# A change to a kernel

A Trainium2 kernel in Tile for eight cores. Each change is traced through the code before it is run; then its result is given, and at the end why.

## The inputs

From the reference program:

~~~python
D_MODEL = 1024
BATCH = 1
SEQ = 1024
DEPTH = 1
D_A = 512
D_B = 512
N_HEADS = 8
HEAD_DIM = 64
D_C = N_HEADS * HEAD_DIM
CONV_WIDTH = 31
CHUNK = 128
N_GROUPS_B = 4
GROUP_DIM_B = D_B // N_GROUPS_B
Q_BLOCK = 128
N_BRANCHES = 3
EPS = 1e-6
SPLIT_SIZES = (N_BRANCHES * D_MODEL, 2 * D_A, D_A, 2 * D_B, D_B, D_C, D_C, D_C, D_C, N_HEADS)
N_IN = N_BRANCHES * D_MODEL + 3 * D_A + 3 * D_B + 4 * D_C + N_HEADS
kernel_name = "hybrid_gated_conformer_gmlp_fox"
_first_inputs = setup_float32
_narrow_inputs = setup_float32
~~~

The reference program's inputs, by name, type and shape, before any split over the cores:

~~~text
x: bfloat16 [1, 1024, 1024]
norm_g: bfloat16 [1, 1024]
w_in: bfloat16 [1, 1024, 8200]
b_gate: bfloat16 [1, 3072]
conv_w: bfloat16 [1, 31, 512]
conv_b: bfloat16 [1, 512]
conv_norm_g: bfloat16 [1, 512]
conv_norm_b: bfloat16 [1, 512]
w_a: bfloat16 [1, 512, 1024]
gmlp_norm_g: bfloat16 [1, 512]
w_s: bfloat16 [1, 4, 128, 128]
b_s: bfloat16 [1, 4, 128]
w_b: bfloat16 [1, 512, 1024]
q_norm_g: bfloat16 [1, 64]
k_norm_g: bfloat16 [1, 64]
b_f: bfloat16 [1, 8]
w_c: bfloat16 [1, 512, 1024]
w_out: bfloat16 [1, 1024, 1024]
~~~

## The kernel

This version passes the check below.

~~~python
import numpy as np
import ml_dtypes
import concourse.bass as bass
import concourse.tile as tile
from concourse import mybir
from concourse.libnrt import (
    PhysicalAddress,
    get_dma_mask_from_physical,
    logical_to_physical_core_id,
)
BF = mybir.dt.bfloat16
F32 = mybir.dt.float32
I32 = mybir.dt.int32
ALU = mybir.AluOpType
ACTF = mybir.ActivationFunctionType
AX = mybir.AxisListType
EPS = 1e-6
NEG = -1e30
ALL = ("core_a", "core_b", "hbm")
GROUPS = [list(range(8))]
LNEXP = "natural_log_exp_and_others"
EXPTANH = "exp_and_others"
_W = dict(I4=32, J0=36, J1=36, J2=36, J3=36, D4=4, D12=4, MS=128, MT=128, TRI=128, BLK=128, IND=4, UP=64)
_OFF = {}
_o = 0
for _n, _w in _W.items():
    _OFF[_n] = _o
    _o += _w
C_END = _o
C_SPLIT = _OFF["MS"]
def input_shard_spec():
    return {
        "x": (None, ALL, None),
        "conv_w": (None, None, ALL),
        "conv_b": (None, ALL),
        "conv_norm_g": (None, ALL),
        "conv_norm_b": (None, ALL),
        "gmlp_norm_g": (None, ALL),
        "w_a": (None, None, ALL),
        "w_b": (None, None, ALL),
        "w_c": (None, None, ALL),
        "w_s": (None, ("core_a", "core_b"), None, None),
        "b_s": (None, ("core_a", "core_b"), None),
        "b_f": (None, ALL),
    }
def _constants():
    c = np.zeros((128, C_END), np.float32)
    p = np.arange(128)[:, None]
    f = np.arange(128)[None, :]
    def put(n, a):
        c[:, _OFF[n]:_OFF[n] + _W[n]] = a
    put("MS", np.where(f > p, NEG, 0.0))
    put("MT", np.where(f < p, NEG, 0.0))
    put("TRI", p <= f)
    put("BLK", (p // 64 == f // 64) / 64.0)
    put("I4", (p % 32) == np.arange(32)[None, :])
    sh = np.arange(36)[None, :] // 4
    po = np.arange(36)[None, :] % 4
    for pi in range(4):
        put("J%d" % pi, 0.5 * (p == 30 - 4 * sh + pi - po) * (p <= 30))
    put("IND", (p // 32) == np.arange(4)[None, :])
    put("D4", (p < 4) * (p == np.arange(4)[None, :]))
    put("D12", (p < 12) * (p // 3 == np.arange(4)[None, :]))
    a = np.arange(8)
    put("UP", np.broadcast_to((a[None, :] < a[:, None]).reshape(1, 64), (128, 64)))
    return c.astype(ml_dtypes.bfloat16)
class _InOrder:
    def __init__(self, tc, eng):
        self._tc, self._eng, self._last = tc, eng, None
    def chain(self, ins):
        if self._last is not None:
            self._tc.add_manual_dep(
                ins, self._last.name,
                mybir.DependencyInfo(mybir.DependencyClass.NoSync, mybir.DependencyReason.SCHED_ONLY),
                reason="engine order")
        self._last = ins
    def __getattr__(self, name):
        fn = getattr(self._eng, name)
        def call(*a, **k):
            r = fn(*a, **k)
            self.chain(r.ins)
            return r
        return call
def _sync(tc, later, earlier, why):
    tc.add_manual_dep(
        later.ins, earlier.ins.name,
        mybir.DependencyInfo(mybir.DependencyClass.Sync, mybir.DependencyReason.DATA),
        reason=why,
    )
def kernel(tc, ins, outs):
    with tc.sbuf_pool(name="sb", bufs=1) as sb, tc.psum_pool(name="pw", bufs=4) as pw, \
            tc.psum_pool(name="pn", bufs=4) as pn:
        _body(tc, ins, outs, sb, pw, pn)
def _body(tc, ins, outs, sb, pw, pn):
    nc = tc.nc
    V, S, G, T, SP = (_InOrder(tc, e) for e in (nc.vector, nc.scalar, nc.gpsimd, nc.tensor, nc.sync))
    out = outs[0]
    w_in = ins["w_in"][0]
    def st(name, shape, dt=BF):
        return sb.tile(shape, dt, name=name, tag=name)
    def psw():
        return pw.tile([128, 512], F32, name="psw", tag="psw")
    def psn():
        return pn.tile([128, 512], F32, name="psn", tag="psn")
    mm = T.matmul
    xs = st("xs", [128, 1024])
    S.dma_start(out=xs[:, 0:512], in_=ins["x"][0, :, 0:512])
    S.dma_start(out=xs[:, 512:1024], in_=ins["x"][0, :, 512:1024])
    pid = nc.sync.partition_id()
    idt = st("idt", [128, 128])
    V.memset(idt[:], 0.0)
    G.affine_select(out=idt[:], in_=idt[:], compare_op=ALU.not_equal, fill=1.0, base=0, pattern=[[-1, 128]], channel_multiplier=1)
    ident = idt[:]
    ngr = st("ngr", [8, 128])
    S.dma_start(out=ngr[:], in_=ins["norm_g"][0].rearrange("(k p) -> k p", p=128))
    S.preload_act_table_set(LNEXP)
    def wload(dst, off, n):
        return SP.dma_start(
            out=dst, in_=w_in[:, bass.ds(off + pid * n, n)].rearrange("(k p) c -> p k c", p=128))
    def sec(s):
        return 3072 + 512 * s
    U_, G_, ZA, UB, VB, ZB, Q_, K_, VV, CZ = range(10)
    w_qk = st("w_qk", [128, 8, 128])
    w_vv = st("w_vv", [128, 8, 129])
    w_ug = st("w_ug", [128, 8, 128])
    w_zz = st("w_zz", [128, 8, 128])
    w_uc = st("w_uc", [128, 8, 128])
    w_g = st("w_g", [128, 8, 3, 128])
    wload(w_ug[:, :, 0:64], sec(U_), 64)
    wload(w_ug[:, :, 64:128], sec(G_), 64)
    wfr = st("wfr", [128, 8])
    SP.dma_start(out=wfr[:], in_=w_in[bass.ds(pid * 128, 128), 8192:8200])
    wload(w_vv[:, :, 0:64], sec(VB), 64)
    wload(w_vv[:, :, 64:128], sec(VV), 64)
    cst = st("cst", [128, C_END])
    consts = nc.inline_tensor(_constants(), name="consts")
    def C(n, rows=slice(0, 128)):
        return cst[rows, _OFF[n]:_OFF[n] + _W[n]]
    par = st("par", [128, 12])
    for i, n in enumerate(("conv_b", "conv_norm_g", "conv_norm_b")):
        for g in range(2):
            SP.dma_start(out=par[:, 2 * i + g:2 * i + g + 1], in_=ins[n][0:1, 32 * g:32 * g + 32].to_broadcast([4, 32]))
    SP.dma_start(out=par[:, 6:7], in_=ins["gmlp_norm_g"][0:1, :].to_broadcast([2, 64]))
    SP.dma_start(out=par[0:64, 7:8], in_=ins["q_norm_g"][0].rearrange("(c u) -> c u", u=1))
    SP.dma_start(out=par[64:128, 7:8], in_=ins["k_norm_g"][0].rearrange("(c u) -> c u", u=1))
    SP.dma_start(out=par[:, 8:9], in_=ins["b_f"][0:1, :].to_broadcast([128, 1]))
    SP.dma_start(out=par[:, 9:12], in_=ins["b_gate"][0].rearrange("(g c p) -> g c p", g=3, p=128)[
        :, bass.ds(pid, 1), :].rearrange("g c p -> p (g c)"))
    hT = st("hT", [128, 8, 1024])
    wfT = st("wfT", [128, 8, 1])
    vall = st("vall", [128, 8, 8], F32)
    call = st("call", [128, 8, 16], F32)
    exA = [st("exA%d" % c, [128, 8, 256]) for c in range(2)]
    exB = [st("exB%d" % c, [128, 8, 256]) for c in range(2)]
    exC = [st("exC%d" % c, [128, 8, 256]) for c in range(2)]
    mr = [st("mr%d" % i, [128, 8, n]) for i, n in enumerate((64, 32, 32))]
    ev = [st("ev%d" % o, [128, 8, 256]) for o in range(4)]
    warm = st("warm", [128, 512])
    V.memset(warm[:], 0.0)
    ones = st("ones", [128, 128])
    V.memset(ones[:], 1.0)
    qx = st("qx", [128, 1024])
    kx = st("kx", [128, 1024])
    V.memset(qx[64:96, :], 0.0)
    V.memset(qx[64:76, :], 1.0)
    epsc = st("epsc", [128, 1], F32)
    V.memset(epsc[:], EPS)
    mhalf = st("mhalf", [128, 8], F32)
    V.memset(mhalf[:], -0.5)
    shared = [hT[:], wfT[:], vall[:], call[:], ] + [t[:] for t in exA + exB + exC + mr + ev]
    with tc.collective(replica_groups=GROUPS, shared_outs=shared, sems=23) as cc:
        sem = list(cc.sems)
        nsem = [0]
        def new_sem():
            nsem[0] += 1
            return sem[nsem[0] - 1]
        class Batch:
            def __init__(self):
                self.sem, self.inc, self.acq = new_sem(), 0, []
            def send(self, dst, src, acq, **kw):
                self.inc += cc.remote_dma_broadcast_einops(dst, src, remote_sem=self.sem, **kw)
                self.acq.append(acq)
                trig = cc.last_trigger
                G.chain(trig.ins)
                return trig
            def done(self):
                cc.wait_inc(self.sem, self.inc, acquire=self.acq)
        def send(dst, src, acq, **kw):
            b = Batch()
            trig = b.send(dst, src, acq, **kw)
            b.done()
            return trig
        wps = psn()
        def warmup(n, wps=wps):
            for _ in range(n):
                mm(wps[:], lhsT=warm[:, 0:128], rhs=warm[:], start=True, stop=True)
        warmup(5)
        ssa = st("ssa", [128, 3], F32)
        junk = st("junk", [128, 1024])
        V.tensor_tensor_reduce(out=junk[:, 0:512], in0=xs[:, 0:512], in1=xs[:, 0:512], scale=1.0 / 1024,
                               scalar=EPS, op0=ALU.mult, op1=ALU.add, accum_out=ssa[:, 1:2])
        S.activation(out=junk[:, 704:1024], in_=xs[:, 704:1024], func=ACTF.Square, accum_out=ssa[:, 0:1])
        V.tensor_tensor_reduce(out=junk[:, 512:704], in0=xs[:, 512:704], in1=xs[:, 512:704], scale=1.0 / 1024,
                               scalar=ssa[:, 1:2], op0=ALU.mult, op1=ALU.add, accum_out=ssa[:, 2:3])
        rl = st("rl", [128, 1], F32)
        rx = st("rx", [128, 1])
        ng = st("ng", [128, 8], F32)
        tps = [psw(), psw()]
        ngp = psn()
        for k in range(8):
            mm(tps[k // 4][:, (k % 4) * 128:(k % 4) * 128 + 128], lhsT=xs[:, k * 128:(k + 1) * 128], rhs=ident, start=True, stop=True)
            if k == 1:
                mm(ngp[:, 0:8], lhsT=ngr[:], rhs=idt[0:8, 0:8], start=True, stop=True)
        xT = st("xT", [128, 1024])
        V.tensor_copy(xT[:, 0:256], tps[0][:, 0:256])
        V.tensor_copy(ng[:], ngp[:, 0:8])
        S.activation(out=rl[:], in_=ssa[:, 0:1], func=ACTF.Ln, scale=1.0 / 1024, bias=ssa[:, 2:3])
        S.activation(out=rx[:], in_=rl[:], func=ACTF.Exp, scale=-0.5)
        S.activation(out=xT[:, 256:512], in_=tps[0][:, 256:512], func=ACTF.Copy)
        S.activation(out=xT[:, 512:1024], in_=tps[1][:], func=ACTF.Copy)
        S.preload_act_table_set(EXPTANH)
        hTl = st("hTl", [128, 8, 128])
        rxb = psn()
        mm(rxb[:, 0:128], lhsT=rx[:].to_broadcast([128, 128]), rhs=ident, start=True, stop=True)
        trig = []
        send(wfT[:], wfr[:].unsqueeze(2), wfT[:], rearrange="R p S t -> S p R t")
        S.activation(out=w_vv[:, :, 128:129], in_=wfT[:], func=ACTF.Copy)
        def scaled(k, lo, hi):
            V.scalar_tensor_tensor(out=hTl[:, k, lo:hi], in0=xT[:, k * 128 + lo:k * 128 + hi], scalar=ng[:, k:k + 1],
                                   in1=rxb[:, lo:hi], op0=ALU.mult, op1=ALU.mult)
        for h in range(2):
            scaled(0, 64 * h, 64 * h + 64)
            bt = Batch()
            at = hT[:, 0, :].rearrange("p (r h t) -> p h r t", r=8, h=2)[:, h]
            trig.append(bt.send(at, hTl[:, 0, 64 * h:64 * h + 64], at, repeat="R p t -> S p R t"))
            bt.done()
        for k in range(1, 8):
            scaled(k, 0, 128)
            if k != 7:
                bt = Batch()
            trig.append(bt.send(hT[:, k, :].rearrange("p (r t) -> p r t", r=8), hTl[:, k, :], hT[:, k, :],
                                repeat="R p t -> S p R t"))
            if k != 6:
                bt.done()
        warmup(2)
        d = SP.dma_start(out=cst[:, 0:C_SPLIT], in_=consts[:, 0:C_SPLIT])
        _sync(tc, d, trig[5], "behind the gather of h")
        cw = st("cw", [31, 64])
        SP.dma_start(out=cw[:], in_=ins["conv_w"][0])
        wsr = st("wsr", [128, 128])
        SP.dma_start(out=wsr[:], in_=ins["w_s"][0, 0])
        wload(w_qk[:, :, 0:64], sec(Q_), 64)
        wload(w_qk[:, :, 64:128], sec(K_), 64)
        SP.dma_start(out=cst[:, C_SPLIT:], in_=consts[:, C_SPLIT:])
        bsb = st("bsb", [128, 128])
        SP.dma_start(out=bsb[:], in_=ins["b_s"][0].to_broadcast([128, 128]))
        wload(w_uc[:, :, 0:64], sec(UB), 64)
        wload(w_uc[:, :, 64:128], sec(CZ), 64)
        wload(w_zz[:, :, 0:64], sec(ZA), 64)
        wload(w_zz[:, :, 64:128], sec(ZB), 64)
        wload(w_g[:, :, 0, :], 0, 128)
        u_ps, g_ps = psw(), psw()
        vv_ps = [psn(), psn(), psw()]
        def by_phase(p, w, k, hs=(None,)):
            for hf_ in hs:
                for g in range(2):
                    for ph in range(4):
                        o = p[32 * ph:32 * ph + 32, 256 * g:256 * g + 256]
                        i_ = hT[:, k, ph:1024:4]
                        if hf_ is not None:
                            o, i_ = (v.rearrange("p (r h q) -> p h r q", r=8, h=2)[:, hf_] for v in (o, i_))
                        mm(o, lhsT=w[:, k, 32 * g:32 * g + 32], rhs=i_,
                           start=(k == 0 and g == 0 and not hf_), stop=(k == 7 and g == 1))
        def by_half(p, w, k):
            for h in range(2):
                mm(p[64 * h:64 * h + 64, :], lhsT=w[:, k, :], rhs=hT[:, k, h * 512:(h + 1) * 512],
                   start=(k == 0), stop=(k == 7))
        def first_ug(ks):
            for k in ks:
                for hs in (((0,), (1,)) if k == 0 else ((None,),)):
                    by_phase(g_ps, w_ug[:, :, 64:128], k, hs)
                    by_phase(u_ps, w_ug[:, :, 0:64], k, hs)
        def first_vv(ks):
            for k in ks:
                for t in range(8):
                    mm(vv_ps[t // 3][:, (t % 3) * 129:(t % 3) * 129 + 129], lhsT=hT[:, k, t * 128:(t + 1) * 128],
                       rhs=w_vv[:, k, :], start=(k == 0 and t % 3 == 0), stop=(k == 7 and t in (2, 5, 7)))
        first_ug((0,))
        first_vv((0, 1))
        first_ug((1, 2))
        first_vv((2, 3))
        first_ug((3, 4))
        first_vv((4, 5, 6, 7))
        prm = psn()
        mm(prm[:, 128:256], lhsT=wsr[:], rhs=ident, start=True, stop=True)
        for pi in range(4):
            for g in range(2):
                mm(prm[32 * pi:32 * pi + 32, 36 * g:36 * g + 36], lhsT=cw[:, 32 * g:32 * g + 32],
                   rhs=C("J%d" % pi, slice(0, 31)), start=True, stop=True)
        cwt = st("cwt", [128, 72])
        V.tensor_copy(cwt[:], prm[:, 0:72])
        wsT = st("wsT", [128, 128])
        pf = st("pf", [128, 12], F32)
        V.tensor_copy(pf[:], par[:])
        hf = st("hf", [128, 12], F32)
        V.tensor_scalar(out=hf[:], in0=pf[:], scalar1=0.5, scalar2=None, op0=ALU.mult)
        hq = st("hq", [128, 1], F32)
        V.tensor_scalar(out=hq[:], in0=pf[:, 7:8], scalar1=0.125, scalar2=None, op0=ALU.mult)
        gng = pf[:, 6:7]
        d12 = st("d12", [12, 4], F32)
        G.tensor_copy(d12[:], C("D12", slice(0, 12)))
        dg = st("dg", [128, 72, 32])
        G.tensor_tensor(out=dg[:], in0=cwt[:].unsqueeze(2).to_broadcast([128, 72, 32]),
                        in1=C("I4").unsqueeze(1).to_broadcast([128, 72, 32]), op=ALU.mult)
        app = st("app", [128, 2, 264])
        G.memset(app[:, :, 0:8], 0.0)
        vx = st("vx", [128, 8, 65])
        G.memset(vx[:, :, 64:65], 1.0)
        G.memset(kx[64:96, :], 0.0)
        G.memset(kx[96:100, :], 1.0)
        msw = st("msw", [128, 512])
        G.memset(msw[:, 0:512], 0.0)
        G.tensor_copy(msw[:, 384:512], C("MS"))
        first_ug((5, 6, 7))
        vb = st("vb", [128, 8, 64])
        vsq = st("vsq", [128, 8, 64], F32)
        fx = st("fx", [128, 8], F32)
        pvs = []
        for b in range(3):
            n = 3 if b < 2 else 2
            pvs.append((vv_ps[b][:, 0:n * 129].rearrange("p (t c) -> p t c", c=129), slice(3 * b, 3 * b + n)))
        for pv, tt in pvs:
            V.tensor_scalar(out=fx[:, tt], in0=pv[:, :, 128], scalar1=pf[:, 8:9], scalar2=None, op0=ALU.add)
        fa = st("fa", [128, 8], F32)
        fe = st("fe", [128, 8], F32)
        fl = st("fl", [128, 8], F32)
        V.scalar_tensor_tensor(out=fa[:], in0=fx[:], scalar=-1.0, in1=fx[:], op0=ALU.mult, op1=ALU.max)
        tg = st("tg", [128, 2, 256])
        S.activation(out=tg[:], in_=g_ps[:].rearrange("p (g q) -> p g q", g=2), func=ACTF.Tanh, scale=0.5)
        V.scalar_tensor_tensor(out=app[:, :, 8:264], in0=tg[:], scalar=1.0, in1=u_ps[:].rearrange("p (g q) -> p g q", g=2),
                               op0=ALU.add, op1=ALU.mult)
        S.preload_act_table_set(LNEXP)
        S.activation(out=fe[:], in_=fa[:], func=ACTF.Exp, scale=-1.0)
        S.activation(out=fl[:], in_=fe[:], func=ACTF.Ln, bias=1.0)
        for pv, tt in pvs:
            V.tensor_copy(vb[:, tt, :], pv[:, :, 0:64])
        for pv, tt in pvs:
            S.activation(out=vsq[:, tt, :], in_=pv[:, :, 0:64], func=ACTF.Square)
        l2 = st("l2", [128, 2, 8], F32)
        lr = st("lr", [128, 2, 8], F32)
        l3 = st("l3", [128, 3, 2, 8])
        lfm = st("lfm", [128, 8, 8], F32)
        V.scalar_tensor_tensor(out=l2[:, 0, :], in0=fx[:], scalar=0.0, in1=fl[:], op0=ALU.min, op1=ALU.subtract)
        V.tensor_tensor(out=lfm[:], in0=l2[:, 0, :].unsqueeze(1).to_broadcast([128, 8, 8]),
                        in1=C("UP").rearrange("p (j i) -> p j i", i=8), op=ALU.mult)
        V.tensor_reduce(out=l2[:, 1, :], in_=lfm[:], axis=AX.X, op=ALU.add)
        V.tensor_copy(l3[:, 0], l2[:])
        V.tensor_tensor(out=lr[:], in0=l2[:], in1=l3[:, 0], op=ALU.subtract)
        V.tensor_copy(l3[:, 1], lr[:])
        V.tensor_tensor(out=l3[:, 2], in0=lr[:], in1=l3[:, 1], op=ALU.subtract)
        V.tensor_tensor(out=wsT[:], in0=prm[:, 128:256], in1=C("TRI"), op=ALU.mult)
        vst = st("vst", [128, 8], F32)
        V.tensor_reduce(out=vst[:], in_=vsq[:], axis=AX.X, op=ALU.add)
        tv = send(vall[:], vst[:], vall[:], repeat="R p f -> S p R f")
        for pv, tt in pvs:
            S.activation(out=vx[:, tt, 0:64], in_=pv[:, :, 64:128], func=ACTF.Copy)
        qk_ps = [psw(), psw()]
        for h in range(2):
            for k in range(8):
                mm(qk_ps[h][:], lhsT=w_qk[:, k, :], rhs=hT[:, k, h * 512:(h + 1) * 512], start=(k == 0), stop=(k == 7))
        sqk = st("sqk", [128, 1024])
        rqk = st("rqk", [128, 1024], F32)
        for h in range(2):
            S.activation(out=sqk[:, h * 512:(h + 1) * 512], in_=qk_ps[h][:], func=ACTF.Square)
        cps2 = psn()
        def conv(ss):
            for i in ss:
                g, s = divmod(i, 9)
                mm(cps2[:, 256 * g:256 * g + 256], lhsT=dg[:, 36 * g + 4 * s:36 * g + 4 * s + 4, :].rearrange("p j c -> p (j c)"),
                   rhs=app[:, g, 8 - s:264 - s], start=(s == 0), stop=(s == 8))
        conv(range(0, 6))
        cps = psn()
        for i in range(3):
            mm(cps[:, 0:8], lhsT=C("TRI"), rhs=l3[:, i, 0, :], start=(i == 0), stop=False)
        for i in range(3):
            mm(cps[:, 0:8], lhsT=ones[:], rhs=l3[:, i, 1, :], start=False, stop=(i == 2))
        ssp = [psn(), psn()]
        conv(range(6, 9))
        mm(ssp[0][:], lhsT=C("BLK"), rhs=sqk[:, 0:512], start=True, stop=True)
        conv(range(9, 12))
        mm(ssp[1][:], lhsT=C("BLK"), rhs=sqk[:, 512:1024], start=True, stop=True)
        for h in range(2):
            S.activation(out=rqk[:, h * 512:(h + 1) * 512], in_=ssp[h][:], func=ACTF.Ln, bias=epsc[:])
            S.activation(out=rqk[:, h * 512:(h + 1) * 512], in_=rqk[:, h * 512:(h + 1) * 512], func=ACTF.Exp, scale=-0.5)
        cd = st("cd", [128, 8, 3])
        c2 = st("c2", [128, 8], F32)
        V.tensor_scalar(out=cd[:, :, 0], in0=cps[:, 0:8], scalar1=-1.0, scalar2=None, op0=ALU.mult)
        V.scalar_tensor_tensor(out=c2[:], in0=cps[:, 0:8], scalar=-1.0, in1=cd[:, :, 0], op0=ALU.mult, op1=ALU.subtract)
        V.tensor_copy(cd[:, :, 1], c2[:])
        V.tensor_tensor(out=cd[:, :, 2], in0=c2[:], in1=cd[:, :, 1], op=ALU.subtract)
        cdp = [cps[0:12, 128 + 128 * h:256 + 128 * h] for h in range(2)]
        for h in range(2):
            mm(cdp[h], lhsT=cd[:, 4 * h:4 * h + 4, :].rearrange("p j s -> p (j s)"), rhs=ident, start=True, stop=True)
        conv(range(12, 18))
        V.tensor_tensor(out=kx[64:76, 0:512].rearrange("p (j q) -> p j q", j=4),
                        in0=cdp[0].unsqueeze(1).to_broadcast([12, 4, 128]),
                        in1=C("D12", slice(0, 12)).unsqueeze(2).to_broadcast([12, 4, 128]), op=ALU.mult)
        for h in range(2):
            r = slice(h * 512, (h + 1) * 512)
            V.scalar_tensor_tensor(out=qx[0:64, r], in0=qk_ps[h][0:64, :], scalar=hq[0:64, 0:1],
                                   in1=rqk[0:64, r], op0=ALU.mult, op1=ALU.mult)
            V.scalar_tensor_tensor(out=kx[0:64, r], in0=qk_ps[h][64:128, :], scalar=pf[64:128, 7:8],
                                   in1=rqk[64:128, r], op0=ALU.mult, op1=ALU.mult)
        csb = st("csb", [128, 2, 256])
        csq = st("csq", [128, 2, 256])
        for g in range(2):
            S.activation(out=csb[:, g, :], in_=cps2[:, 256 * g:256 * g + 256], func=ACTF.Identity, bias=pf[:, g:g + 1])
        for j in range(4):
            S.activation(out=kx[64:76, 512 + j * 128:512 + (j + 1) * 128], in_=cdp[1], func=ACTF.Copy,
                         scale=d12[:, j:j + 1])
        S.preload_act_table_set(EXPTANH)
        rv = st("rv", [128, 8], F32)
        rvi = st("rvi", [128, 8], F32)
        vh = st("vh", [128, 4, 2, 64])
        def tree8(E, name, src, n):
            t4 = st(name + "4", [128, 4, n], F32)
            t2 = st(name + "2", [128, 2, n], F32)
            t1 = st(name + "1", [128, n], F32)
            E.tensor_tensor(out=t4[:], in0=src[:, 0:4, :], in1=src[:, 4:8, :], op=ALU.add)
            E.tensor_tensor(out=t2[:], in0=t4[:, 0:2, :], in1=t4[:, 2:4, :], op=ALU.add)
            E.tensor_tensor(out=t1[:], in0=t2[:, 0, :], in1=t2[:, 1, :], op=ALU.add)
            return t1
        rvs = tree8(G, "rvs", vall, 8)
        G.tensor_scalar(out=rv[:], in0=rvs[:], scalar1=1.0 / 512, scalar2=EPS, op0=ALU.mult, op1=ALU.add)
        G.tensor_tensor(out=rvi[:], in0=rv[:], in1=mhalf[:], op=ALU.pow)
        for h in range(2):
            G.tensor_tensor(out=vh[:, :, h, :], in0=vb[:, 4 * h:4 * h + 4, :],
                            in1=rvi[:, 4 * h:4 * h + 4].unsqueeze(2).to_broadcast([128, 4, 64]), op=ALU.mult)
        V.tensor_tensor(out=csq[:], in0=csb[:], in1=csb[:], op=ALU.mult)
        cz_ps, ub_ps = psw(), psw()
        for k in range(8):
            by_half(cz_ps, w_uc[:, :, 64:128], k)
        for k in range(8):
            by_half(ub_ps, w_uc[:, :, 0:64], k)
        stp = psn()
        for m in range(2):
            for i, src in enumerate((csb, csq)):
                for g in range(2):
                    mm(stp[:, 8 * m + 4 * i:8 * m + 4 * i + 4], lhsT=src[:, g, m * 128:(m + 1) * 128], rhs=C("IND"),
                       start=(g == 0), stop=(g == 1))
        cstat = st("cstat", [128, 16], F32)
        V.tensor_copy(cstat[:], stp[:, 0:16])
        ts = send(call[:], cstat[:], call[:], repeat="R p f -> S p R f")
        d = wload(w_g[:, :, 1, :], 1024, 128)
        _sync(tc, d, tv, "behind the gmlp statistics")
        wload(w_g[:, :, 2, :], 2048, 128)
        w_abc = [st("w_%s" % n, [128, 4, 128]) for n in "abc"]
        for i, (n, wt) in enumerate(zip("bac", (w_abc[1], w_abc[0], w_abc[2]))):
            src = ins["w_" + n][0].rearrange("(r q j) c -> q r j c", q=4, j=16)
            for q in range(4):
                SP.dma_start(out=wt[:, q, :], in_=src[q])
        wo = st("wo", [128, 8, 1024])
        for k in range(8):
            SP.dma_start(out=wo[:, k, :], in_=ins["w_out"][0, k * 128:(k + 1) * 128, :])
        xr = [st("xr%d" % i, [128, 512 if i == 0 else 256]) for i in range(3)]
        for i, (p0, n) in enumerate(((0, 64), (64, 32), (96, 32))):
            nb = 128 // n
            for b in range(nb):
                w = 1024 // nb
                SP.dma_start(out=xr[i][n * b:n * b + n, :], in_=ins["x"][0, p0:p0 + n, b * w:b * w + w])
        ubs = st("ubs", [128, 512])
        tcz = st("tcz", [128, 512])
        czs = st("czs", [128, 512])
        scz = st("scz", [128, 512])
        S.activation(out=tcz[:], in_=cz_ps[:], func=ACTF.Tanh, scale=0.5)
        S.activation(out=czs[:], in_=cz_ps[:], func=ACTF.Copy)
        S.activation(out=ubs[:], in_=ub_ps[:], func=ACTF.Copy)
        nm = st("nm", [128, 8])
        nm1 = st("nm1", [128, 4], F32)
        junk2 = st("junk2", [128, 512])
        def scores(i):
            w = 128 * (i + 1)
            for lo in range(0, w, 512):
                n = min(512, w - lo)
                p = psn()
                mm(p[:, 0:n], lhsT=qx[0:76, i * 128:(i + 1) * 128], rhs=kx[0:76, lo:lo + n], start=True, stop=True)
                if lo + n < w:
                    V.tensor_reduce(out=nm1[:, i - 4:i - 3], in_=p[:, 0:n], axis=AX.X, op=ALU.max, negate=True)
                else:
                    V.tensor_tensor_reduce(out=junk2[:, 0:n], in0=p[:, 0:n], in1=msw[:, 512 - n:512], scale=-1.0,
                                           scalar=nm1[:, i - 4:i - 3] if lo else 3e38, op0=ALU.add, op1=ALU.min,
                                           accum_out=nm[:, i:i + 1])
        def maxrow(h):
            p = psn()
            mm(p[0:4, 0:128], lhsT=nm[:, 4 * h:4 * h + 4], rhs=ident, start=True, stop=True)
            V.tensor_tensor(out=qx[96:100, h * 512:(h + 1) * 512].rearrange("p (j q) -> p j q", j=4),
                            in0=p[0:4, 0:128].unsqueeze(1).to_broadcast([4, 4, 128]),
                            in1=C("D4", slice(0, 4)).unsqueeze(2).to_broadcast([4, 4, 128]), op=ALU.mult)
        qxv = qx[0:100, :].rearrange("p (r c t) -> p r c t", r=8, c=2)
        packs = ((0,), (1, 7), (2, 6), (3, 5), (4,))
        poff = {}
        off = 0
        for j in (0, 1, 2, 6, 3, 4, 5, 7):
            off += 64 * (j % 2)
            poff[j] = off
            off += (8 - j) * 64
        pt = [st("pt%d" % c, [128, off]) for c in range(2)]
        for c in range(2):
            for j in (1, 3, 5, 7):
                G.memset(pt[c][:, poff[j] - 64:poff[j]], 0.0)
        def probs(c, fill=()):
            for n_, pk in enumerate(packs):
                for f in fill[n_:n_ + 1]:
                    f()
                p = psn()
                o = 0
                for j in pk:
                    n = (8 - j) * 64
                    mm(p[:, o:o + n].rearrange("p (r t) -> p r t", t=64), lhsT=kx[0:100, j * 128:(j + 1) * 128],
                       rhs=qxv[:, j:8, c, :], start=True, stop=False)
                    mm(p[:, o:o + 64], lhsT=ident, rhs=cst[:, _OFF["MT"] + 64 * c:_OFF["MT"] + 64 * c + 64], start=False, stop=True)
                    o += n
                if pk[0] % 2:
                    o = 0
                    for j in pk:
                        n = (8 - j) * 64
                        S.activation(out=pt[c][:, poff[j]:poff[j] + n], in_=p[:, o:o + n], func=ACTF.Exp)
                        o += n
                else:
                    S.activation(out=pt[c][:, poff[pk[0]]:poff[pk[0]] + o], in_=p[:, 0:o], func=ACTF.Exp)
        rden = [st("rden%d" % c, [128, 4], F32) for c in range(2)]
        on = [st("on%d" % c, [128, 2, 2, 64]) for c in range(2)]
        oc = [st("oc%d" % c, [128, 4, 64]) for c in range(2)]
        def attend(c):
            po = psn()
            pov = po[:, 0:260].rearrange("p (i d) -> p i d", d=65)
            for i in range(4):
                for j in range(2 * i + 2):
                    o = poff[j] + (2 * i - j) * 64
                    mm(pov[:, i, :], lhsT=pt[c][:, o:o + 128], rhs=vx[:, j, :],
                       start=(i == 0 and j == 0), stop=(i == 3 and j == 7))
            V.reciprocal(out=rden[c][:], in_=pov[:, :, 64])
            V.tensor_tensor(out=on[c][:].rearrange("p i h d -> p h i d"), in0=pov[:, :, 0:64].rearrange("p (h i) d -> p h i d", h=2),
                            in1=rden[c][:].rearrange("p (h i) -> p h i", h=2).unsqueeze(3).to_broadcast([128, 2, 2, 64]), op=ALU.mult)
        def attend_out(c):
            p = psn()
            for i in range(2):
                mm(p[:, i * 128:i * 128 + 128], lhsT=on[c][:, i, :, :].rearrange("p h d -> p (h d)"), rhs=ident, start=True, stop=True)
            V.tensor_tensor(out=oc[c][:], in0=p[:, 0:256].rearrange("p (r t) -> p r t", r=4),
                            in1=scz[:].rearrange("p (r c t) -> p r c t", r=4, c=2)[:, :, c, :], op=ALU.mult)
        wide = [st("wide%d" % i, [128, 8, 32]) for i in range(3)]
        def ln_cols():
            ct = tree8(G, "ct", call, 16)
            ctv = ct[:].rearrange("p (m s h) -> p m s h", m=2, s=2)
            t8 = [st("ln%d" % i, [128, 8], F32) for i in range(3)]
            tv_ = [t[:].rearrange("p (m h) -> p m h", h=4) for t in t8]
            rt = float(np.sqrt(512.0))
            G.tensor_tensor(out=tv_[0], in0=ctv[:, :, 0, :], in1=ctv[:, :, 0, :], op=ALU.mult)
            G.tensor_scalar(out=t8[0][:], in0=t8[0][:], scalar1=-1.0 / 512, scalar2=None, op0=ALU.mult)
            G.tensor_tensor(out=tv_[1], in0=ctv[:, :, 1, :], in1=tv_[0], op=ALU.add)
            G.tensor_scalar(out=t8[1][:], in0=t8[1][:], scalar1=0.0, scalar2=512 * EPS, op0=ALU.max, op1=ALU.add)
            G.tensor_tensor(out=t8[2][:], in0=t8[1][:], in1=mhalf[:], op=ALU.pow)
            G.tensor_scalar(out=wide[0][:], in0=t8[2][:].unsqueeze(2).to_broadcast([128, 8, 32]), scalar1=rt, scalar2=None, op0=ALU.mult)
            rb = wide[0][:, :, 0].rearrange("p (m h) -> p m h", h=4)
            G.tensor_tensor(out=tv_[0], in0=ctv[:, :, 0, :], in1=rb, op=ALU.mult)
            G.tensor_scalar(out=t8[0][:], in0=t8[0][:], scalar1=-1.0 / 512, scalar2=None, op0=ALU.mult)
            G.tensor_copy(wide[1][:], t8[0][:].unsqueeze(2).to_broadcast([128, 8, 32]))
            G.tensor_tensor(out=wide[2][:], in0=t8[0][:].unsqueeze(2).to_broadcast([128, 8, 32]), in1=wide[1][:], op=ALU.subtract)
        def ln_bcast():
            wv = [w[:].rearrange("p (m h) c -> p m (h c)", h=4) for w in wide]
            rsb, nbb = psn(), psn()
            for m in range(2):
                o = slice(m * 128, (m + 1) * 128)
                mm(rsb[:, o], lhsT=wv[0][:, m, :], rhs=ident, start=True, stop=True)
            for m in range(2):
                o = slice(m * 128, (m + 1) * 128)
                mm(nbb[:, o], lhsT=wv[1][:, m, :], rhs=ident, start=True, stop=False)
                mm(nbb[:, o], lhsT=wv[2][:, m, :], rhs=ident, start=False, stop=True)
            return rsb, nbb
        def ln_apply(rsb, nbb):
            t1 = st("t1", [128, 2, 256], F32)
            t2 = st("t2", [128, 2, 256])
            ty = st("ty", [128, 2, 256])
            yy = st("yy", [128, 2, 256])
            V.tensor_tensor(out=t1[:], in0=csb[:], in1=rsb[:, 0:256].unsqueeze(1).to_broadcast([128, 2, 256]), op=ALU.mult)
            V.tensor_tensor(out=t2[:], in0=t1[:], in1=nbb[:, 0:256].unsqueeze(1).to_broadcast([128, 2, 256]), op=ALU.add)
            V.scalar_tensor_tensor(out=sza[:], in0=tza[:], scalar=1.0, in1=za_ps[:], op0=ALU.add, op1=ALU.mult)
            for g in range(2):
                S.activation(out=ty[:, g, :], in_=t2[:, g, :], func=ACTF.Tanh, scale=hf[:, 2 + g:3 + g], bias=hf[:, 4 + g:5 + g])
                V.tensor_scalar(out=yy[:, g, :], in0=t2[:, g, :], scalar1=hf[:, 2 + g:3 + g], scalar2=hf[:, 4 + g:5 + g], op0=ALU.mult, op1=ALU.add)
            V.tensor_tensor(out=yy[:], in0=yy[:], in1=sza[:].rearrange("p (g q) -> p g q", g=2), op=ALU.mult)
            for c in range(2):
                tv_, yv_ = (t[:].rearrange("p g (r c t) -> p g r c t", r=8, c=2)[:, :, :, c, :] for t in (ty, yy))
                for g in range(2):
                    V.scalar_tensor_tensor(out=aac[c][:, g, :].rearrange("p (r t) -> p r t", r=8), in0=tv_[:, g], scalar=1.0,
                                           in1=yv_[:, g], op0=ALU.add, op1=ALU.mult)
        def spread(dst, src, batch):
            return batch.send(dst[:], src, dst[:], repeat="R (i j) m -> S (R j) i m", sizes={"j": 16})
        tgate = st("tgate", [128, 3, 2, 512])
        hv = hT[:].rearrange("p k (r c t) -> p k r c t", r=8, c=2)
        class Gate:
            def __init__(self, g, c):
                self.g, self.c, self.k, self.p = g, c, 0, psw()
            def step(self, n):
                for k in range(self.k, self.k + n):
                    mm(self.p[:].rearrange("p (r t) -> p r t", r=8), lhsT=w_g[:, k, self.g, :], rhs=hv[:, k, :, self.c, :],
                       start=(k == 0), stop=(k == 7))
                self.k += n
            def act(self):
                S.activation(out=tgate[:, self.g, self.c, :], in_=self.p[:], func=ACTF.Tanh, scale=0.5,
                             bias=hf[:, 9 + self.g:10 + self.g])
        def gate(g, c):
            x_ = Gate(g, c)
            x_.step(8)
            x_.act()
        za_ps, zb_ps = psw(), psw()
        tza = st("tza", [128, 512])
        tzb = st("tzb", [128, 512])
        sza = st("sza", [128, 512])
        szb = st("szb", [128, 512])
        ubz = st("ubz", [128, 512])
        def idle():
            pass
        ln_cols()
        aac = [st("aa%d" % c, [128, 2, 128]) for c in range(2)]
        bbc = [st("bb%d" % c, [128, 4, 64]) for c in range(2)]
        for i in range(4):
            scores(i)
        g00 = Gate(0, 0)
        g00.step(4)
        scores(4)
        g00.step(4)
        scores(5)
        g00.act()
        g10 = Gate(1, 0)
        g10.step(4)
        scores(6)
        g10.step(4)
        maxrow(0)
        scores(7)
        g10.act()
        for k in range(8):
            by_phase(za_ps, w_zz[:, :, 0:64], k)
        S.activation(out=tza[:], in_=za_ps[:], func=ACTF.Tanh, scale=0.5)
        rsb, nbb = ln_bcast()
        maxrow(1)
        g20 = Gate(2, 0)
        g20.step(4)
        g01 = Gate(0, 1)
        def z_gates():
            ln_apply(rsb, nbb)
            for k in range(8):
                by_half(zb_ps, w_zz[:, :, 64:128], k)
            S.activation(out=tzb[:], in_=zb_ps[:], func=ACTF.Tanh, scale=0.5)
        def mix():
            mxp = psn()
            for n in range(4):
                mm(mxp[:, n * 128:(n + 1) * 128], lhsT=vh[:, n, :, :].rearrange("p h c -> p (h c)"), rhs=wsT[:], start=True, stop=True)
            mxs = st("mxs", [128, 512], F32)
            V.scalar_tensor_tensor(out=mxs[:].rearrange("p (n t) -> p n t", n=4), in0=mxp[:].rearrange("p (n t) -> p n t", n=4),
                                   scalar=gng, in1=bsb[:].unsqueeze(1).to_broadcast([128, 4, 128]), op0=ALU.mult, op1=ALU.add)
            V.scalar_tensor_tensor(out=szb[:], in0=tzb[:], scalar=1.0, in1=zb_ps[:], op0=ALU.add, op1=ALU.mult)
            V.tensor_tensor(out=ubz[:], in0=ubs[:], in1=szb[:], op=ALU.mult)
            for c in range(2):
                V.tensor_tensor(out=bbc[c][:], in0=mxs[:].rearrange("p (r c t) -> p r c t", r=4, c=2)[:, :, c, :],
                                in1=ubz[:].rearrange("p (r c t) -> p r c t", r=4, c=2)[:, :, c, :], op=ALU.mult)
            V.scalar_tensor_tensor(out=scz[:], in0=tcz[:], scalar=1.0, in1=czs[:], op0=ALU.add, op1=ALU.mult)
        probs(0, (idle, idle, z_gates, idle, idle))
        mix()
        g20.step(4)
        g20.act()
        attend(0)
        bt, bt1 = Batch(), Batch()
        spread(exA[0], aac[0][:].rearrange("p g q -> p (g q)"), bt)
        spread(exA[1], aac[1][:].rearrange("p g q -> p (g q)"), bt1)
        spread(exB[0], bbc[0][:].rearrange("p r t -> p (r t)"), bt)
        bt.done()
        probs(1, (idle, idle, lambda: g01.step(4), idle, lambda: attend_out(0)))
        bt = Batch()
        spread(exC[0], oc[0][:].rearrange("p r t -> p (r t)"), bt)
        bt.done()
        g01.step(4)
        g01.act()
        bt = bt1
        spread(exB[1], bbc[1][:].rearrange("p r t -> p (r t)"), bt)
        attend(1)
        g11 = Gate(1, 1)
        g11.step(3)
        attend_out(1)
        spread(exC[1], oc[1][:].rearrange("p r t -> p (r t)"), bt)
        bt.done()
        pieces = ((0, 0, 64), (1, 0, 32), (1, 32, 32))
        vA = [e[:].rearrange("p (f b) (g r t) -> p f b g r t", f=4, b=2, g=2, r=8) for e in exA]
        vB = [e[:].rearrange("p (h q) (r t) -> p h q r t", h=2, r=4) for e in exB]
        vC = [e[:].rearrange("p (h q) (r t) -> p h q r t", h=2, r=4) for e in exC]
        gv = tgate[:].rearrange("p g c (r t) -> p g c r t", r=8)
        mb = [[st("mb%d_%d" % (i, g), [128, 8, pc_[2]]) for g in range(3)] for i, pc_ in enumerate(pieces)]
        mab = [st("mab%d" % i, [128, 8, pc_[2]]) for i, pc_ in enumerate(pieces)]
        mg = [st("mg%d" % i, [128, 8, pc_[2]]) for i, pc_ in enumerate(pieces)]
        def gated(i, g, y):
            c, t0, tn = pieces[i]
            V.scalar_tensor_tensor(out=mb[i][g][:], in0=gv[:, g, c, :, t0:t0 + tn], scalar=1.0,
                                   in1=y[:, 0:8 * tn].rearrange("p (r t) -> p r t", r=8), op0=ALU.add, op1=ALU.mult)
        def y_ab(i):
            c, t0, tn = pieces[i]
            yb = psw()
            ybv = yb[:, 0:8 * tn].rearrange("p (h r t) -> p h r t", h=2, r=4)
            for q in range(4):
                mm(ybv, lhsT=w_abc[1][:, q, :], rhs=vB[c][:, :, q, :, t0:t0 + tn], start=(q == 0), stop=(q == 3))
            ya = psw()
            yav = ya[:, 0:8 * tn].rearrange("p (r t f) -> p f r t", r=8, f=4)
            for q in range(4):
                g, b = divmod(q, 2)
                mm(yav, lhsT=w_abc[0][:, q, :], rhs=vA[c][:, :, b, g, :, t0 // 4:(t0 + tn) // 4], start=(q == 0), stop=(q == 3))
            gated(i, 1, yb)
            gated(i, 0, ya)
            V.tensor_tensor(out=mab[i][:], in0=mb[i][0][:], in1=mb[i][1][:], op=ALU.add)
        mrt = {}
        def y_c(i):
            c, t0, tn = pieces[i]
            yc = psw()
            for q in range(4):
                mm(yc[:, 0:8 * tn].rearrange("p (h r t) -> p h r t", h=2, r=4), lhsT=w_abc[2][:, q, :],
                   rhs=vC[c][:, :, q, :, t0:t0 + tn], start=(q == 0), stop=(q == 3))
            gated(i, 2, yc)
            V.tensor_tensor(out=mg[i][:], in0=mab[i][:], in1=mb[i][2][:], op=ALU.add)
            mrt[i] = send(mr[i][:], mg[i][:], mr[i][:], rearrange="R p S t -> S p R t")
        ops = {}
        def project_out(i, o, lo, n, k0=0, k1=8):
            tn = pieces[i][2]
            nb = 128 // tn
            if k0 == 0:
                ops[o] = psn()
            op = ops[o]
            for k in range(k0, k1):
                for b in range(nb):
                    at = b * (1024 // nb) + lo
                    mm(op[tn * b:tn * b + tn, 0:n], lhsT=mr[i][:, k, :], rhs=wo[:, k, at:at + n], start=(k == 0), stop=(k == 7))
            if k1 == 8:
                V.scalar_tensor_tensor(out=ev[o][:, 0, :], in0=op[:, 0:n], scalar=0.25, in1=xr[i][:, lo:lo + n],
                                       op0=ALU.mult, op1=ALU.add)
        parts = (slice(1, 8),)
        def deliver(os_):
            sms = [[new_sem() for h in parts] for o in os_]
            for arm in tc.SwitchCoreId([mybir.EngineType.Pool], n=128):
                r = arm.logical % 8
                base = arm.logical - r
                root = logical_to_physical_core_id(base)
                dst = PhysicalAddress.from_phys(root)
                mask = get_dma_mask_from_physical(arm.pa.phys, root)
                for o, sm in zip(os_, sms):
                    if r == 0:
                        for h, q_ in enumerate(parts):
                            tot = sum(bin(get_dma_mask_from_physical(logical_to_physical_core_id(base + q), root)).count("1")
                                      for q in range(q_.start, q_.stop))
                            cc.wait_inc(sm[h], tot, acquire=[ev[o][:, q_, :]])
                    else:
                        cc.remote_dma(ev[o][:, r, :], ev[o][:, 0, :], remote_sem=sm[0], pid=dst.pnc,
                                      routing_id=dst.rid, dma_engine_mask=mask)
        def store(i, o, lo, n):
            c, t0, tn = pieces[i]
            nb = 128 // tn
            rows = out[0].rearrange("(r p) f -> p r f", p=128)[64 * c + t0:64 * c + t0 + tn]
            for rs in ((slice(0, 4), slice(4, 8)) if False and i == 0 else (slice(0, 8),)):
                for b in range(nb):
                    at = b * (1024 // nb) + lo
                    d = SP.dma_start(out=rows[:, rs, at:at + n], in_=ev[o][tn * b:tn * b + tn, rs, :])
                    if o == 1 and b == 0:
                        _sync(tc, d, mrt[2], "behind the last exchange")
        y_ab(0)
        y_c(0)
        g11.step(5)
        g11.act()
        y_ab(1)
        project_out(0, 0, 0, 256)
        deliver((0,))
        project_out(0, 1, 256, 256, 0, 6)
        g21 = Gate(2, 1)
        g21.step(4)
        g21.step(4)
        g21.act()
        y_c(1)
        y_ab(2)
        y_c(2)
        project_out(0, 1, 256, 256, 6)
        project_out(1, 2, 0, 256)
        project_out(2, 3, 0, 256)
        deliver((1, 2, 3))
        with tc.If(pid == 0):
            if True:
                store(0, 0, 0, 256)
                store(0, 1, 256, 256)
                store(1, 2, 0, 256)
                store(2, 3, 0, 256)
~~~

## The check

Each version is built for the chip and then run in the instruction-level simulator with its race detector on. The run must end, and the outputs must be finite and agree with the reference within bounds. A version can fail by a data race, a semaphore race, a deadlock, NaN or inf, wrong values, a read of memory that it has not written, or a refusal by the build. The simulator fills memory that was never written with NaN and refuses most reads of bytes that still belong to an earlier tile. Tile gives a tile its slot at its first write; tiles of one tag take their slots in the order in which the code first writes them, while other ready work may be reordered; a deadlock over slots is found when the kernel is built. The race detector takes semaphore waits and drains, with what follows from them, as order. Queue order serves between TensorE's matmuls and transposes, except in the row-tile case below; on another engine it does not order a compute instruction's write after an earlier compute instruction's read, whatever the distance. It also counts as data races, when nothing orders them, two engines on one PSUM bank and 32-partition quadrant, reads included; two matmuls from different row tiles of one tiling mode into one bank and quadrant; and two Pool instructions in which different Q7 cores both read or both write the same 16 partitions, the cores being counted from each operand's start partition. A wait on an engine's compute instruction covers its earlier compute instructions. Most reads of SBUF or PSUM bytes last written under another tensor's name are refused, padding included.

## Change 1, to the kernel above

~~~diff
--- before.py
+++ after.py
@@ -168,7 +168,7 @@
     mhalf = st("mhalf", [128, 8], F32)
     V.memset(mhalf[:], -0.5)
     shared = [hT[:], wfT[:], vall[:], call[:], ] + [t[:] for t in exA + exB + exC + mr + ev]
-    with tc.collective(replica_groups=GROUPS, shared_outs=shared, sems=23) as cc:
+    with tc.collective(replica_groups=GROUPS, shared_outs=shared, sems=25) as cc:
         sem = list(cc.sems)
         nsem = [0]
         def new_sem():
@@ -715,7 +715,7 @@
             gated(i, 1, yb)
             gated(i, 0, ya)
             V.tensor_tensor(out=mab[i][:], in0=mb[i][0][:], in1=mb[i][1][:], op=ALU.add)
-        mrt = {}
+        mrt, lsm = {}, {}
         def y_c(i):
             c, t0, tn = pieces[i]
             yc = psw()
@@ -724,7 +724,10 @@
                    rhs=vC[c][:, :, q, :, t0:t0 + tn], start=(q == 0), stop=(q == 3))
             gated(i, 2, yc)
             V.tensor_tensor(out=mg[i][:], in0=mab[i][:], in1=mb[i][2][:], op=ALU.add)
-            mrt[i] = send(mr[i][:], mg[i][:], mr[i][:], rearrange="R p S t -> S p R t")
+            kw = {}
+            if i:
+                lsm[i] = kw["local_sem"] = new_sem()
+            mrt[i] = send(mr[i][:], mg[i][:], mr[i][:], rearrange="R p S t -> S p R t", **kw)
         ops = {}
         def project_out(i, o, lo, n, k0=0, k1=8):
             tn = pieces[i][2]
~~~

### Trace

1. The diff, hunk by hunk.
   - `sems=23` becomes `sems=25`: two more semaphores in `cc.sems`.
   - `mrt = {}` becomes `mrt, lsm = {}, {}`: a Python dictionary only.
   - In `y_c(i)`, for `i` of 1 and 2, `lsm[i] = kw["local_sem"] = new_sem()`, and `**kw` goes to `send`. It concerns `mr[1]`, `mr[2]`, `mg[1]`, `mg[2]` and semaphores. No tile, tag, bank, shape or index changes.

2. Semaphore count. `new_sem` is reached as follows: the `wfT` send takes 1 (total 1); the two half batches of `k = 0` take 2 (3); `k = 1..6` each open a `Batch`, and `k = 7` reuses that of `k = 6` (9). `tv` makes 10 and `ts` 11. `bt, bt1 = Batch(), Batch()` makes 13, and the `exC[0]` batch 14. The three `y_c` sends make 17. `deliver((0,))` takes 1 (18), and `deliver((1, 2, 3))` takes 3 (21). The old constant 23 therefore left two unused. The new total is 23 of 25, so `sem[nsem[0] - 1]` ends at `sem[22]`. No index runs out.

3. Is 25 too many for the chip? The Trainium skill (Architecture) gives 256 hardware semaphores per NeuronCore. Twenty-five plus the scheduler's 27 stays far below. How many the runtime and the library reserve is not printed, but growth is two.

4. Does the argument reach the right call? `send(dst, src, acq, **kw)` calls `b.send(dst, src, acq, **kw)`, and `Batch.send` calls `cc.remote_dma_broadcast_einops(dst, src, remote_sem=self.sem, **kw)`. For `i = 0`, `kw` is empty and the call is as before. For `i = 1, 2` it carries `rearrange=...` and `local_sem=...`, with no duplicate keyword. The call's signature is not printed, so whether `local_sem` is accepted rests on the builder.

5. Do two semaphores get mixed? In `y_c(1)`, `lsm[1] = new_sem()` runs before `Batch()` takes the next one, so the local and remote semaphores differ. By number, `y_c(0)` uses index 14, `deliver((0,))` 15, `y_c(1)` 16 local and 17 remote, `y_c(2)` 18 local and 19 remote, and the last deliver 20, 21 and 22. All cores trace the same Python order, and the core-dependent arms open only after `sms` is built, so a remote index means the same on each core.

6. Does the wait on arrival still count correctly? `self.inc +=` adds the call's return and `done()` waits on `self.sem`. If the return counted local increments as well, the wait would never be met. The name `remote_sem` and the one-number return suggest the remote count only; the printed lines do not decide it further.

7. Who waits for `lsm[1]` and `lsm[2]`? A search of the lines finds none: `lsm` is written and never read. Can a wait be met by different increments? No wait exists on either, so no threshold is ambiguous. What remains is a clear at the end of the collective or kernel that is not ordered with the local increments. No clear is printed. On the receiving side `mr[2]` is waited on by each core, but this does not show that the core's own send has raised its local semaphore.

8. Is the source protected if an explicit local semaphore takes over completion from the scheduler? `mg[1]` and `mg[2]` come from `st("mg%d" % i, ...)`, each its own tag with `bufs=1`, and are written once by `V.tensor_tensor(out=mg[i][:], ...)`. Nothing later writes them, and no later tile shares their slot. A missing local wait therefore exposes no write after read. The read of `mg[i]` after VectorE's write is still a dependency on a tile.

9. Is the destination protected? `mr[1]` and `mr[2]` are written only by this exchange and read by `project_out(1, ...)` and `project_out(2, ...)`, behind `cc.wait_inc(self.sem, self.inc, acquire=[mr[i]])`. The local semaphore plays no part there.

10. Stores: `_sync(tc, d, mrt[2], "behind the last exchange")` needs the trigger, which `Batch.send` still returns from `cc.last_trigger`. Only ordering for speed hangs on it. The data of `ev[1]` is waited for by `deliver` on core 0. `G.chain(trig.ins)` is unchanged, so Pool order is too.

11. Weighing. No byte is read, written or reused in a new order. The risks are a builder refusal of the keyword or of a semaphore nobody waits on, and an unordered end-of-kernel clear; none is established by the printed lines. The riskiest new access is the local increment of `lsm[2]` late in the kernel, which no wait or data use depends on, since `mg[2]` is written once under its own tag. The forecast is a pass, with a semaphore race the leading alternative.

Verdict before the run: it passes the check (chance of passing: 57 in 100).

### Result

The version failed with a semaphore race.

~~~text
concourse.bass_interp.WorkerRaceCondition: Worker process crashed during simulation: 2 (exit code 1), 3 (exit code 1), 4 (exit code 1), 5 (exit code 1), 6 (exit code 1), 7 (exit code 1), 8 (exit code 1)
Worker 2 raised bass_rust.SemaphoreRace: Pool (I-3846) clears semaphore 117:collective_16_88 from 16 to 0 but is not ordered after these increments of it, which may then land after it:
Pool (I-1336) (incremented it to 16)
(The other workers' errors are in this exception's `raised`, and on stderr.)
~~~

## Trying a fix

Step 7 found this fault. Semaphore 117, `collective_16_88`, is by step 5's index 16 `lsm[1]`; Pool I-1336 raised it to 16, and Pool I-3846 cleared it. `lsm[2]` has the same slip. Each needs 16 announced, against `mg[i]`, so the kernel's end waits before clearing.

~~~diff
--- before.py
+++ after.py
@@ -729,4 +729,6 @@
                 lsm[i] = kw["local_sem"] = new_sem()
             mrt[i] = send(mr[i][:], mg[i][:], mr[i][:], rearrange="R p S t -> S p R t", **kw)
+            if i:
+                cc.wait_inc(lsm[i], 16, acquire_for_writing=[mg[i][:]])
         ops = {}
         def project_out(i, o, lo, n, k0=0, k1=8):
~~~

The announced 16 on `lsm[1]` and `lsm[2]` is waited for at the end of the kernel, which orders both local increments before the clears. Nothing writes `mg[i]` after the send, so no engine is held earlier and no cycle arises. The count of 16 is the message's for `lsm[1]` and likely the same for `lsm[2]`, whose send has the same form. Semaphores stay at 23 of 25. The main risk is a different count. Chance of passing: 88 in 100.

The patched version passed the check.

The run confirms that announcing 16 on both semaphores lets the check pass; the patched version was not run on a chip. The patch cures the fault: the end of the kernel now waits for both counts. No overlap and no part of the change is given up. The forecast's 16 for `lsm[2]` was inferred from the like send in `y_c(1)`, and this run bears it out. The printed code shows no other place to mend.

## Why change 1 failed

A clear must be ordered after every earlier increment of its semaphore. The message states this rule, and for the semaphores of `cc.sems` the end of the kernel supplies the order only for counts that were announced.

Before the change, each `send` in `y_c` took only a remote semaphore from `new_sem()`, and `done()` announced that count through `cc.wait_inc(self.sem, self.inc, acquire=self.acq)`. No local semaphore was passed, so no semaphore from `new_sem()` was left unannounced.

On a chip nothing printed shows harm to the data: `mg[i]` is not rewritten. Not run on a chip.

The trace in hindsight. Step 7 is where the forecast went wrong. It found that `lsm` is "written and never read" and even named the end-of-kernel clear, then set the matter aside with "No clear is printed". It took comfort in "no threshold is ambiguous", although the check's own list names a semaphore race as a failure and nothing printed ordered the local increments before a clear. Every other semaphore from `new_sem()` has a `cc.wait_inc`, through `done()` or in the `r == 0` arm of `deliver`; the two local ones are the exceptions, and that contrast was printed.

Step 11 repeated the error by offering as reassurance that "no wait or data use depends on" the increment. The patched version supplies the missing waits and leaves the data accesses as they were.

The recount of step 2 holds: 21 semaphores before and 23 after, the last index 22. Step 5's indices also hold. Steps 8 and 9 are right about data, but data safety does not order a clear.

To carry over. When a collective send raises a semaphore from `cc.sems`, local or remote, look for a `cc.wait_inc` that announces its full count. Without one, or another wait that orders them, the clear at the end of the kernel is not ordered after the increments, even where the source tile is never rewritten.
